# A change to a kernel

A Trainium2 kernel in Tile for eight cores. Each change is traced through the code before it is run; then its result is given, and at the end why.

## The inputs

From the reference program:

~~~python
D_MODEL = 1024
BATCH = 1
SEQ = 512
DEPTH = 2
EPS = 1e-6
HEAD_DIM = 64
MIX_WIDTH = D_MODEL
N_GROUPS = 4
GROUP_WIDTH = MIX_WIDTH // N_GROUPS
POOL_WINDOWS = (2, 4, 8, 16)
POOL_GROUP = GROUP_WIDTH // len(POOL_WINDOWS)
SWA_Q_HEADS = GROUP_WIDTH // HEAD_DIM
SWA_KV_HEADS = 2
SWA_GQA = SWA_Q_HEADS // SWA_KV_HEADS
SWA_WINDOW = 128
SWA_BLOCK = SWA_WINDOW
CONV_WIDTH = 3
DIFF_HEADS = GROUP_WIDTH // HEAD_DIM
DIFF_QK_DIM = HEAD_DIM // 2
DIFF_V_DIM = HEAD_DIM
Q_BLOCK = 128
SPLITS = (GROUP_WIDTH,
          SWA_Q_HEADS * HEAD_DIM, SWA_KV_HEADS * HEAD_DIM, SWA_KV_HEADS * HEAD_DIM,
          GROUP_WIDTH, GROUP_WIDTH, GROUP_WIDTH,
          DIFF_HEADS * 2 * DIFF_QK_DIM, DIFF_HEADS * 2 * DIFF_QK_DIM, DIFF_HEADS * DIFF_V_DIM)
IN_PROJ_WIDTH = sum(SPLITS)
PEER_HEADS = 8
PEER_KEYS = 128
PEER_EXPERTS = PEER_KEYS * PEER_KEYS
PEER_QUERY_DIM = 256
PEER_HALF = PEER_QUERY_DIM // 2
PEER_TOPK = 16
PEER_TOKEN_BLOCK = 128
_drawn_inputs = setup_float32
def setup_float32(seed: int = 0) -> dict:
    key = jax.random.key(0)
    ks = jax.random.split(key, 24)
    nrm = lambda k, shape, scale: jax.random.normal(k, shape, jnp.float32) * scale
    gain = lambda k, shape: 1.0 + 0.02 * jax.random.normal(k, shape, jnp.float32)
    L = DEPTH
    return {
        "x": nrm(ks[0], (BATCH, SEQ, D_MODEL), 1.0),
        "norm1_g": gain(ks[1], (L, D_MODEL)),
        "w_in": nrm(ks[2], (L, D_MODEL, IN_PROJ_WIDTH), D_MODEL ** -0.5),
        "w_pool": nrm(ks[3], (L, len(POOL_WINDOWS), POOL_GROUP, POOL_GROUP), POOL_GROUP ** -0.5),
        "swa_q_norm": gain(ks[4], (L, HEAD_DIM)),
        "swa_k_norm": gain(ks[5], (L, HEAD_DIM)),
        "swa_sinks": nrm(ks[6], (L, SWA_Q_HEADS), 1.0),
        "conv_w": nrm(ks[7], (L, CONV_WIDTH, GROUP_WIDTH), CONV_WIDTH ** -0.5),
        "diff_q_norm": gain(ks[8], (L, DIFF_QK_DIM)),
        "diff_k_norm": gain(ks[9], (L, DIFF_QK_DIM)),
        "lam_q1": nrm(ks[10], (L, DIFF_QK_DIM), 0.1),
        "lam_k1": nrm(ks[11], (L, DIFF_QK_DIM), 0.1),
        "lam_q2": nrm(ks[12], (L, DIFF_QK_DIM), 0.1),
        "lam_k2": nrm(ks[13], (L, DIFF_QK_DIM), 0.1),
        "out_norm_g": gain(ks[14], (L, MIX_WIDTH)),
        "w_out": nrm(ks[15], (L, MIX_WIDTH, D_MODEL), MIX_WIDTH ** -0.5),
        "norm2_g": gain(ks[16], (L, D_MODEL)),
        "w_query": nrm(ks[17], (L, D_MODEL, PEER_HEADS * PEER_QUERY_DIM), D_MODEL ** -0.5),
        "sub_keys": nrm(ks[18], (L, 2, PEER_KEYS, PEER_HALF), PEER_HALF ** -0.5),
        "peer_u": nrm(ks[19], (L, PEER_EXPERTS, D_MODEL), D_MODEL ** -0.5),
        "peer_v": nrm(ks[20], (L, PEER_EXPERTS, D_MODEL), PEER_HEADS ** -0.5),
    }
def setup_float32(seed=0):
    import zlib
    import numpy as np
    out = dict(_drawn_inputs(seed))
    spreads = {}
    factors = {'swa_q_norm': 2.946,
     'swa_k_norm': 2.768,
     'swa_sinks': 8.0,
     'diff_q_norm': 2.854,
     'diff_k_norm': 2.723}
    for name, (base, spread) in spreads.items():
        noise = np.random.default_rng([zlib.crc32(name.encode()), seed]).standard_normal(out[name].shape)
        drawn = base * np.exp(spread * noise) if base else spread * noise
        out[name] = __import__('jax').numpy.asarray(drawn.astype(out[name].dtype))
    for name, factor in factors.items():
        out[name] = (out[name] * factor).astype(out[name].dtype)
    return out
def setup_inputs():
    return {k: jnp.asarray(v).astype(jnp.bfloat16) for k, v in setup_float32(0).items()}
~~~

## The kernel

This version passes the check below. Parts that the changes do not touch are left out, as marked.

~~~python
import math
import numpy as np
import concourse.bass as bass
from concourse import mybir
BF = mybir.dt.bfloat16
F32 = mybir.dt.float32
HF = mybir.dt.float16
U32 = mybir.dt.uint32
OP = mybir.AluOpType
AF = mybir.ActivationFunctionType
AX = mybir.AxisListType
RG = [list(range(8))]
ALL = ("core_a", "core_b", "hbm")
EPS = 1e-6
NEG = -1.0e30
def input_shard_spec():
    return {
        "x": (None, ALL, None),
        "w_query": (None, None, ALL),
        "peer_u": (None, ALL, None),
        "peer_v": (None, ALL, None),
    }
# ... lines 23 to 57 left out
        bs = np.where((dist >= 0) & (dist < 128), -sb * dist, NEG)
        b0 = np.where(j >= 128, bs, NEG)
# ... lines 60 to 69 left out
        per.append(np.concatenate([bs, b0, kd, own, prev], axis=1))
        first.append(own0)
    return shared_arr.astype(np.float32), offs, np.stack(per).astype(np.float32), np.stack(first).astype(np.float16)
CELLS = ((0, 1, 16), (1, 1, 8), (2, 2, 5), (4, 4, 3), (8, 8, 1))
POFF = {"bs": (0, 256), "b0": (256, 256), "kd": (512, 512), "own": (1024, 128), "prev": (1152, 128)}
def kernel(tc, ins, outs):
    nc = tc.nc
    V, S, PE = nc.vector, nc.scalar, nc.tensor
# ... lines 78 to 93 left out
    with tc.tile_pool(name="cst", bufs=1) as cst, \
            tc.tile_pool(name="wk", bufs=1) as wk, \
            tc.tile_pool(name="big", bufs=1) as big, \
            tc.tile_pool(name="psa", bufs=4, space=bass.MemoryType.PSUM) as psa, \
            tc.tile_pool(name="psb", bufs=2, space=bass.MemoryType.PSUM) as psb, \
            tc.manual_schedule():
        def P1(shape, dt=F32):
            return psa.tile(shape, dt, name="p1", tag="p1")
        def P2(shape, dt=F32):
            return psb.tile(shape, dt, name="p2", tag="p2")
        def W(shape, dt, name, bufs=1, tag=None):
            return wk.tile(shape, dt, name=name, tag=tag or name, bufs=bufs)
        def load(out_, in_, eng=None, after=None):
            d = (eng or nc.sync).dma_start(out=out_, in_=in_)
            if after is not None:
                tc.add_manual_dep(d.ins, after.ins.name, mybir.DependencyInfo(mybir.DependencyClass.Sync, mybir.DependencyReason.DATA), reason="paced load")
            return d
        x_nat = wk.tile([64, 1024], BF, name="x_nat", tag="rsnd", bufs=2)
        load(x_nat[:], ins["x"][0])
        sh = cst.tile([128, sh_np.shape[1]], BF, name="sh")
        load(sh[:], sh_d[:])
        def C(k):
            o, n = OFFS[k]
            return sh[:, o:o + n]
        ident = C("ident")
        epsc = cst.tile([128, 1], F32, name="epsc")
        V.memset(epsc[:], EPS)
        g1s, g2s = [], []
        small = [dict(), dict()]
        def load_gain(name, l):
            t = cst.tile([128, 8], BF, name="%s%d_b" % (name, l))
            load(t[:], ins[name][l].rearrange("(c p) -> p c", p=128), S if name == "norm1_g" and l == 0 else None)
            return t
        g1 = [load_gain("norm1_g", 0), None]
        def wi_loads(l):
            t = W([128, 8, 640], BF, "wi")
            src = ins["w_in"][l]
            def sl(j, off):
                return lambda after=None: load(t[:, :, j * 64:j * 64 + 64], src[:, bass.ds(off, 64)].rearrange("(c p) f -> p c f", p=128), after=after)
            return t, [sl(2, kv * 64 + 512), sl(3, uu * 64 + 1792), sl(0, uu * 64 + 256), sl(1, uu * 64 + 1536),
                       sl(7, uu * 64), sl(8, kv * 64 + 640), sl(9, uu * 64 + 2048),
                       sl(4, uu * 64 + 768), sl(5, uu * 64 + 1280), sl(6, uu * 64 + 1024)]
        wi, wl = wi_loads(0)
        for f in wl[:4]:
            f()
        def PC(k):
            o, n = POFF[k]
            return per[:, o:o + n]
        def small_loads(l, eng=None):
            d = {}
            nm = lambda s: "%s%d" % (s, l)
            gq = cst.tile([128, 2], BF, name=nm("gq"))
            V.memset(gq[:], 0.0)
            load(gq[0:64, 0:1], ins["swa_q_norm"][l].unsqueeze(1), eng)
            load(gq[64:96, 0:1], ins["diff_q_norm"][l].unsqueeze(1))
            load(gq[96:128, 0:1], ins["diff_q_norm"][l].unsqueeze(1), eng)
            load(gq[0:64, 1:2], ins["swa_k_norm"][l].unsqueeze(1))
            load(gq[64:96, 1:2], ins["diff_k_norm"][l].unsqueeze(1), eng)
            load(gq[96:128, 1:2], ins["diff_k_norm"][l].unsqueeze(1))
            d["gq"] = gq
            snb = cst.tile([128, 1], BF, name=nm("snb"))
            load(snb[:], ins["swa_sinks"][l][bass.ds(uu, 1)].unsqueeze(0).broadcast_to([128, 1]))
            d["snb"] = snb
            lamv = cst.tile([128, 4, 32], BF, name=nm("lamv"))
            for j, n in enumerate(("lam_q1", "lam_k1", "lam_q2", "lam_k2")):
                load(lamv[:, j, :], ins[n][l].unsqueeze(0).broadcast_to([128, 32]), eng if j % 2 else None)
            d["lamv"] = lamv
            cwb = cst.tile([64, 3], BF, name=nm("cwb"))
            load(cwb[:], ins["conv_w"][l][:, bass.ds(uu * 64, 64)].rearrange("k c -> c k"))
            d["cwb"] = cwb
            wp = cst.tile([64, 64], BF, name=nm("wp"))
            load(wp[:], ins["w_pool"][l][bass.ds(uu, 1)].rearrange("o c d -> c (o d)"))
            d["wp"] = wp
            gyb = cst.tile([128, 2], BF, name=nm("gyb"))
            og = ins["out_norm_g"][l]
            for m in range(4):
                load(gyb[(m % 2) * 64:(m % 2) * 64 + 64, m // 2:m // 2 + 1], og[bass.ds(uu * 64 + m * 256, 64)].unsqueeze(1))
            d["gyb"] = gyb
            skn = cst.tile([128, 2, 128], BF, name=nm("skn"))
            load(skn[:], ins["sub_keys"][l].rearrange("c k h -> k c h"))
            d["skn"] = skn
            return d
        def small_a(l, d):
            nm = lambda s: "%s%d" % (s, l)
            gq = d["gq"]
            g4 = cst.tile([128, 4], F32, name=nm("g4"))
            V.memset(g4[:], 0.0)
            V.tensor_scalar(g4[0:64, 0:1], gq[0:64, 0:1], 64.0 ** -0.5, None, OP.mult)
            V.tensor_scalar(g4[64:96, 1:2], gq[64:96, 0:1], 32.0 ** -0.5, None, OP.mult)
            V.tensor_scalar(g4[96:128, 2:3], gq[96:128, 0:1], 32.0 ** -0.5, None, OP.mult)
            V.tensor_copy(g4[:, 3:4], gq[:, 1:2])
            d["g4"] = g4
            sn = cst.tile([128, 1], F32, name=nm("sn"))
            V.tensor_copy(sn[:], d["snb"][:])
            d["sn"] = sn
        def small_b(l, d):
            nm = lambda s: "%s%d" % (s, l)
            lamv = d["lamv"]
            pr = cst.tile([128, 2, 32], F32, name=nm("lampr"))
            V.tensor_tensor(pr[:], lamv[:, 0::2, :], lamv[:, 1::2, :], OP.mult)
            ls = cst.tile([128, 4], F32, name=nm("lams"))
            V.tensor_reduce(ls[:, 0:2], pr[:], AX.X, OP.add)
            S.activation(ls[:, 2:4], ls[:, 0:2], AF.Exp)
            li = 0.8 - 0.6 * math.exp(-0.3 * l)
            nl = cst.tile([128, 1], F32, name=nm("nlam"))
            V.tensor_tensor(nl[:], ls[:, 3:4], ls[:, 2:3], OP.subtract)
            V.tensor_scalar(nl[:], nl[:], -li, None, OP.add)
            d["nlam"] = nl
            cw = cst.tile([64, 3], F32, name=nm("cw"))
            V.tensor_copy(cw[:], d["cwb"][:])
            dg = cst.tile([64, 3, 64], BF, name=nm("dgw"))
            for k in range(3):
                V.tensor_scalar(dg[:, k, :], ident[0:64, 0:64], cw[:, k:k + 1], None, OP.mult)
            d["dgw"] = dg
        def small_c(l, d):
            nm = lambda s: "%s%d" % (s, l)
            li = 0.8 - 0.6 * math.exp(-0.3 * l)
            gy = cst.tile([128, 2], F32, name=nm("gy"))
            V.tensor_copy(gy[:], d["gyb"][:])
            V.tensor_scalar(gy[64:128, 1:2], d["gyb"][64:128, 1:2], 1.0 - li, None, OP.mult)
            d["gy"] = gy
            ps = P1([128, 2, 128], BF)
            for c in range(2):
                PE.transpose(ps[:, c, :], d["skn"][:, c, :], ident)
            skT = cst.tile([128, 2, 128], BF, name=nm("skT"))
            V.tensor_copy(skT[:], ps[:])
            d["skT"] = skT
        def W2K(name):
            return big.tile([128, 1024], BF, name=name, tag="w2k", bufs=34)
        def wo_loads(l):
            ts, fs = [], []
            for u in range(4):
                for j in range(2):
                    t = W2K("wo")
                    ts.append(t)
                    for h in range(2):
                        r = j * 512 + h * 256 + u * 64
                        fs.append(lambda after=None, t=t, h=h, r=r: load(t[h * 64:h * 64 + 64, :], ins["w_out"][l, r:r + 64, :], after=after))
            return ts, fs
        def load_wq(l, after=None):
            t = W([128, 8, 256], BF, "wq")
            load(t[:], ins["w_query"][l].rearrange("(c p) f -> p c f", p=128), after=after)
            return t
        def load_u(l, k, after=None):
            t = W2K("un")
            load(t[:], ins["peer_u"][l, k * 128:(k + 1) * 128, :], after=after)
            return t
        def load_v(l, k, after=None):
            t = W2K("vt")
            load(t[:], ins["peer_v"][l, k * 128:(k + 1) * 128, :], after=after)
            return t
        def transpose_u(un, k):
            ps = P1([128, 8, 128], BF)
            for c in range(8):
                PE.transpose(ps[:, c, :], un[:, c * 128:(c + 1) * 128], ident)
            t = big.tile([128, 8, 128], BF, name="ut", tag="w2k", bufs=34)
            if k % 2:
                V.tensor_copy(t[:], ps[:])
            else:
                S.copy(t[:], ps[:])
            return t
        def coll(out_, in_, sem_kw=None, **kw):
            with tc.collective(replica_groups=RG, shared_outs=[out_], sems=1) as cc:
                (r,) = cc.sems
                inc = cc.remote_dma_broadcast_einops(out_, in_, remote_sem=r, **kw)
                cc.wait_inc(r, inc, acquire=[out_])
        def rsqrt(dst, src):
            S.activation(dst, src, AF.Ln, bias=epsc[:, 0:1])
            S.activation(dst, dst, AF.Exp, scale=-0.5)
        def warm(n):
            ps = P1([128, 512])
            for _ in range(n):
                PE.matmul(ps[:], lhsT=ident, rhs=sh[:, 0:512], start=True, stop=True)
        def norm_T(x32, g, xa, t0, n):
            sq = W([128, 8, n], BF, "sqn%d" % n)
            S.activation(sq[:], x32[:, :, t0:t0 + n], AF.Square)
            ms = P1([128, n])
            for c in range(8):
                PE.matmul(ms[:], lhsT=C("ones"), rhs=sq[:, c, :], start=(c == 0), stop=(c == 7))
            xg = W([128, 8, n], F32, "xg", bufs=2, tag="rs")
            V.tensor_tensor(xg[:], x32[:, :, t0:t0 + n], g[:].unsqueeze(2).broadcast_to([128, 8, n]), OP.mult)
            rs = W([128, n], F32, "rsn%d" % n)
            rsqrt(rs[:], ms[:])
            xn = W([128, 8, n], HF, "xn%d" % n)
            last = V.tensor_tensor(xn[:], xg[:], rs[:].unsqueeze(1).broadcast_to([128, 8, n]), OP.mult)
            coll(xa[:].rearrange("p c (r t) -> p c r t", r=8)[:, :, :, t0:t0 + n], xn[:], repeat="R p c t -> S p c R t")
            return last
        def new_xa():
            return W([128, 8, 512], HF, "xa")
        xps = P1([128, 8, 64], BF)
        for c in range(8):
            PE.transpose(xps[:, c, :], x_nat[:, c * 128:(c + 1) * 128], ident[0:64, 0:64])
        S.preload_act_table_set("natural_log_exp_and_others")
        x32 = W([128, 8, 64], F32, "x32", bufs=2)
# ... lines 288 to 294 left out
        per = cst.tile([128, per_np.shape[2]], BF, name="per")
        load(per[:], per_d[bass.ds(uu, 1)].rearrange("o p f -> p (o f)"))
        own0 = cst.tile([128, 128], HF, name="own0")
        load(own0[:], first_d[bass.ds(uu, 1)].rearrange("o p f -> p (o f)"))
        sm = small_loads(0, S)
        uns = [load_u(0, k) for k in range(10)]
        wo, wl = wo_loads(0)
        for f in wl:
# ... lines 303 to 307 left out
        tkt = cst.tile([128, 182], U32, name="tkt")
        load(tkt[:], tk_d[:])
        iot = cst.tile([128, 128, 16], BF, name="iot")
        load(iot[:].rearrange("p a b -> p (a b)"), io_d[:])
        zt = cst.tile([128, 16], BF, name="zt")
        V.memset(zt[:], 0.0)
        for l in range(2):
            uts = {}
            def turn(*ks):
                for k in ks:
                    uts[k] = transpose_u(uns[k], k)
            small_a(l, sm)
            if l == 1:
                turn(0, 1, 2)
                small_b(l, sm)
                small_c(l, sm)
                turn(3, 4, 5, 6)
            def proj(c0, m):
                ps = P1([m, 512])
                for c in range(8):
                    last = PE.matmul(ps[:], lhsT=wi[:, c, c0:c0 + m], rhs=xa[:, c, :], start=(c == 0), stop=(c == 7))
                return ps, last
            def sqr(ps):
                sq = W([128, 512], BF, "sq2", bufs=2)
                S.activation(sq[:], ps, AF.Square)
                return sq
            def stat(sq, blk):
                ms = P1([128, 512])
                PE.matmul(ms[:], lhsT=C(blk), rhs=sq[:], start=True, stop=True)
                rs = W([128, 512], F32, "rs", bufs=2)
                rsqrt(rs[:], ms[:])
                return rs
            vt = W([128, 4, 192], HF, "vtok")
            def vproj(n):
                ps = P1([128, 192])
                for c in range(8):
                    PE.matmul(ps[:], lhsT=xa[:, c, n * 128:(n + 1) * 128], rhs=wi[:, c, 448:640], start=(c == 0), stop=(c == 7))
                (V.tensor_copy if n == 0 else S.copy)(vt[:, n, :], ps[:])
            kps, ki = proj(128, 128)
            if l == 1:
                uns += [load_u(1, k, ki) for k in range(10, 16)]
            ksq = sqr(kps[:])
            qps, _ = proj(0, 128)
            qsq = sqr(qps[:])
            krs = stat(ksq, "blkq")
            vproj(0)
            qrs = stat(qsq, "blkq")
            kn = W([128, 512], HF, "kn")
            V.scalar_tensor_tensor(kn[:], kps[:], sm["g4"][:, 3:4], krs[:], OP.mult, OP.mult)
            qn = []
            for j in range(3):
                t = W([128, 512], HF, "qn%d" % j)
                V.scalar_tensor_tensor(t[:], qps[:], sm["g4"][:, j:j + 1], qrs[:], OP.mult, OP.mult)
                qn.append(t)
            vproj(1)
            sps = P2([128, 4, 256])
            for n in range(4):
                PE.matmul(sps[:, n, :], lhsT=ident, rhs=PC("b0" if n == 0 else "bs"), start=True, stop=False)
                k0 = 0 if n == 0 else (n - 1) * 128
                PE.matmul(sps[:, n, 128 if n == 0 else 0:256], lhsT=qn[0][:, n * 128:(n + 1) * 128], rhs=kn[:, k0:(n + 1) * 128], start=False, stop=True)
            mx = W([128, 4], F32, "mx")
            V.tensor_reduce(mx[:], sps[:], AX.X, OP.max)
            nm = W([128, 4], F32, "nm")
            V.tensor_scalar(nm[:], mx[:], sm["sn"][:, 0:1], -1.0, OP.max, OP.mult)
            pb = W([128, 4, 256], HF, "pb", tag="ob")
            se = W([128, 4], F32, "se")
            es = W([128, 4], F32, "es")
            S.activation(es[:], nm[:], AF.Exp, bias=sm["sn"][:, 0:1])
            for n in range(4):
                S.activation(pb[:, n, :], sps[:, n, :], AF.Exp, bias=nm[:, n:n + 1], accum_out=se[:, n:n + 1])
            dws = [None] * 4
            def diff_scores(n):
                nk = (n + 1) * 128
                dps = P1([128, 2, 256]) if n < 2 else P2([128, 2, 512])
                for m in range(2):
                    PE.matmul(dps[:, m, 0:nk], lhsT=C("sel2"), rhs=PC("kd")[:, 0:nk], start=True, stop=False)
                    PE.matmul(dps[:, m, nk - 128:nk], lhsT=ident, rhs=C("tri"), start=False, stop=False)
                    PE.matmul(dps[:, m, 0:nk], lhsT=qn[1 + m][:, n * 128:(n + 1) * 128], rhs=kn[:, 0:nk], start=False, stop=True)
                dm = W([128, 2], F32, "dm", bufs=4)
                V.tensor_reduce(dm[:], dps[:, :, 0:nk], AX.X, OP.max, negate=True)
                pd = W([128, 2, 512], HF, "pd", bufs=4, tag="wr")
                sd = W([128, 2], F32, "sd", bufs=4)
                for m in range(2):
                    S.activation(pd[:, m, 0:nk], dps[:, m, 0:nk], AF.Exp, bias=dm[:, m:m + 1], accum_out=sd[:, m:m + 1])
                dws[n] = (pd, sd)
            def diff_diag(n):
                pd, sd = dws[n]
                rd = W([128, 2], F32, "rd", bufs=4)
                V.reciprocal(rd[:], sd[:])
                V.tensor_tensor(rd[:, 1:2], rd[:, 1:2], sm["nlam"][:], OP.mult)
                dd = W([128, 2, 128], HF, "dd", bufs=4)
                for m in range(2):
                    V.tensor_scalar(dd[:, m, :], ident, rd[:, m:m + 1], None, OP.mult)
                dws[n] = (pd, dd)
            diff_scores(0)
            diff_scores(1)
            diff_scores(3)
            vproj(2)
            vproj(3)
            if l == 0:
                small_b(l, sm)
            hc, _ = proj(256, 128)
            cs = W([64, 512], F32, "cs", bufs=2, tag="ai")
            S.copy(cs[:], hc[64:128, :])
            zc = W([64, 514], HF, "zc")
            bps, _ = proj(384, 64)
            bs = W([64, 512], F32, "bsb", bufs=2, tag="ai")
            S.copy(bs[:], bps[:])
            V.tensor_tensor(es[:], es[:], se[:], OP.add)
            V.reciprocal(es[:], es[:])
            db = W([128, 4, 128], HF, "db")
            for n in range(4):
                V.tensor_scalar(db[:, n, :], ident, es[:, n:n + 1], None, OP.mult)
            diff_scores(2)
            V.memset(zc[:, 0:2], 0.0)
            V.tensor_tensor(zc[:, 2:514], hc[0:64, :], cs[:], OP.mult)
            dps2 = P1([64, 512])
            for n in range(4):
                PE.matmul(dps2[:, n * 128:(n + 1) * 128], lhsT=vt[:, n, 0:64], rhs=own0[:] if n == 0 else PC("own"), start=True, stop=(n == 0))
                if n:
                    PE.matmul(dps2[:, n * 128:(n + 1) * 128], lhsT=vt[:, n - 1, 0:64], rhs=PC("prev"), start=False, stop=True)
            dpl = W([64, 512], HF, "dpl")
            S.copy(dpl[:], dps2[:])
            wtb = W([128, 4, 2, 128], HF, "wtb", tag="ws")
            tps = P2([128, 4, 2, 128])
            for n in range(4):
                for j in range(2):
                    PE.matmul(tps[:, n, j, :], lhsT=pb[:, n, j * 128:(j + 1) * 128], rhs=db[:, n, :], start=True, stop=True)
            diff_diag(0)
            diff_diag(1)
            V.tensor_copy(wtb[:, 0:2], tps[:, 0:2])
            S.copy(wtb[:, 2:4], tps[:, 2:4])
            diff_diag(3)
            diff_diag(2)
            y0 = P1([128, 512])
            PE.matmul(y0[0:64, :], lhsT=sm["wp"][:], rhs=dpl[:], start=True, stop=True)
            y1 = P1([128, 512])
            for k in range(3):
                PE.matmul(y1[0:64, :], lhsT=sm["dgw"][:, k, :], rhs=zc[:, k:k + 512], start=(k == 0), stop=(k == 2))
            wds = {}
            def diff_tr(n):
                pd, dd = dws[n]
                tp = P1([128, 4, 128])
                for kb in range(n + 1):
                    for m in range(2):
                        PE.matmul(tp[:, kb, :], lhsT=pd[:, m, kb * 128:(kb + 1) * 128], rhs=dd[:, m, :], start=(m == 0), stop=(m == 1))
                wd = W([128, 4, 128], HF, "wd", bufs=2)
                (V.tensor_copy if n % 2 else S.copy)(wd[:, 0:n + 1, :], tp[:, 0:n + 1, :])
                wds[n] = wd
            def diff_pv(n):
                for kb in range(n + 1):
                    PE.matmul(y1[64:128, n * 128:(n + 1) * 128], lhsT=vt[:, kb, 128:192], rhs=wds[n][:, kb, :], start=(kb == 0), stop=(kb == n))
            ysb = W([128, 2, 512], F32, "ysb", tag="oa")
            yn = W([128, 8, 2, 64], HF, "yn", bufs=2, tag="rr")
            def ystat(j, c0, c1):
                sq = W([128, 512], BF, "sq2", bufs=2)
                S.activation(sq[:, c0:c1], ysb[:, j, c0:c1], AF.Square)
                ms = P1([128, 512])
                PE.matmul(ms[:, c0:c1], lhsT=C("blk6"), rhs=sq[:, c0:c1], start=True, stop=True)
                rs = W([128, 512], F32, "rs", bufs=2)
                rsqrt(rs[:, c0:c1], ms[:, c0:c1])
                V.scalar_tensor_tensor(yn[:, c0 // 64:c1 // 64, j, :], ysb[:, j, c0:c1].rearrange("p (s t) -> p s t", t=64), sm["gy"][:, j:j + 1],
                                       rs[:, c0:c1].rearrange("p (s t) -> p s t", t=64), OP.mult, OP.mult)
            diff_tr(0)
            diff_tr(1)
            for n in range(4):
                js = (1,) if n == 0 else (0, 1)
                for j in js:
                    PE.matmul(y0[64:128, n * 128:(n + 1) * 128], lhsT=vt[:, n - 1 + j, 64:128], rhs=wtb[:, n, j, :], start=(j == js[0]), stop=(j == 1))
            if l == 0:
                small_c(l, sm)
            V.tensor_copy(ysb[:, 0, :], y0[:])
            diff_pv(0)
            diff_pv(1)
            diff_tr(3)
            V.tensor_tensor(ysb[0:64, 1, :], y1[0:64, :], bs[:], OP.mult)
            diff_tr(2)
            V.tensor_copy(ysb[64:128, 1, 0:256], y1[64:128, 0:256])
            ystat(0, 0, 512)
            diff_pv(3)
            diff_pv(2)
            V.tensor_copy(ysb[64:128, 1, 256:512], y1[64:128, 256:512])
            ystat(1, 0, 256)
            ystat(1, 256, 512)
            yr = W([128, 8, 128], HF, "yr", bufs=2, tag="rr")
            coll(yr[:], yn[:].rearrange("p s j t -> p s (j t)"), rearrange="R p S f -> S p R f")
            turn(*((0, 1, 2, 3) if l == 0 else (7, 8, 9, 10)))
            ops = P1([128, 8, 64])
            for c in range(8):
                for u in range(4):
                    for j in range(2):
                        PE.matmul(ops[:, c, :], lhsT=wo[u * 2 + j][:, c * 128:(c + 1) * 128], rhs=yr[:, 2 * u, j * 64:(j + 1) * 64],
                                  start=(u == 0 and j == 0), stop=(u == 3 and j == 1))
            xm = W([128, 8, 64], F32, "xm")
            V.tensor_tensor(xm[:], ops[:], x32[:], OP.add)
            xa = new_xa()
            norm_T(xm, g2[l], xa, 0, 64)
            turn(*(range(4, 12) if l == 0 else range(11, 16)))
            if l == 0:
                warm(2)
            else:
                xmh = W([128, 8, 64], BF, "xmh", tag="qn0")
                V.tensor_copy(xmh[:], xm[:])
                xml = W([128, 8, 64], BF, "xml", tag="qn1")
                V.tensor_tensor(xml[:], xm[:], xmh[:], OP.subtract)
                xrp = P2([128, 8, 128])
                for c in range(8):
                    PE.matmul(xrp[0:64, c, :], lhsT=xmh[:, c, :], rhs=ident, start=True, stop=True)
                for c in range(8):
                    PE.matmul(xrp[64:128, c, :], lhsT=xml[:, c, :], rhs=ident, start=True, stop=True)
                xr = W([128, 1024], BF, "xr", tag="rs", bufs=2)
                V.tensor_copy(xr[:], xrp[:].rearrange("p c d -> p (c d)"))
                warm(2)
            S.preload_act_table(AF.Gelu)
            qT = W([128, 2, 4, 8, 16], HF, "qT")
            for c2 in range(2):
                ps = P1([128, 512])
                for c in range(8):
                    PE.matmul(ps[:], lhsT=wq[:, c, c2 * 128:(c2 + 1) * 128], rhs=xa[:, c, :], start=(c == 0), stop=(c == 7))
                (S.copy if c2 == 0 else V.tensor_copy)(qT[:, c2].rearrange("p i r t -> p r i t"), ps[:].rearrange("p (r i t) -> p r i t", r=8, i=4))
            gl = W([128, 16, 8, 4, 16], BF, "gl")
            vts = []
            if l == 0:
                wi, wl = wi_loads(1)
            def hidden(k):
                ps = P1([128, 512])
                for c in range(8):
                    last = PE.matmul(ps[:], lhsT=uts[k][:, c, :], rhs=xa[:, c, :], start=(c == 0), stop=(c == 7))
                vts.append(load_v(l, k, last))
                if l == 0 and k < 10:
                    wl[k](last)
                S.activation(gl[:, k].rearrange("p r i t -> p (r i t)"), ps[:], AF.Gelu)
            hidden(0)
            sk = P2([128, 4, 2, 128])
            for i in range(4):
                for c2 in range(2):
                    PE.matmul(sk[:, i, c2, :], lhsT=qT[:, c2, i].rearrange("p r t -> p (r t)"), rhs=sm["skT"][:, c2, :], start=True, stop=True)
            ske = W([128, 8, 128], F32, "ske", tag="oa")
            v16 = W([128, 2, 4, 16], F32, "v16")
            tmp = W([128, 128], F32, "tkt1", bufs=2)
            for i in range(4):
                V.scalar_tensor_tensor(ske[:, 2 * i:2 * i + 2].bitcast(U32), sk[:, i].bitcast(U32), 0xFFFFFF80,
                                       tkt[:, 0:128].unsqueeze(1).broadcast_to([128, 2, 128]), OP.bitwise_and, OP.bitwise_or)
                for c2 in range(2):
                    src = ske[:, 2 * i + c2, :]
                    V.max(v16[:, c2, i, 0:8], src)
                    tmp = W([128, 128], F32, "tkt1", bufs=2)
                    V.match_replace(tmp[:], v16[:, c2, i, 0:8], src, -3.0e38)
                    V.max(v16[:, c2, i, 8:16], tmp[:])
            for k in range(1, 6):
                hidden(k)
                if l == 0 and k < 5:
                    turn(11 + k)
            ixi = W([128, 2, 4, 16], U32, "ixi")
            V.tensor_scalar(ixi[:], v16[:].bitcast(U32), 127, None, OP.bitwise_and)
            ixf = W([128, 8, 16], BF, "ixf")
            V.tensor_copy(ixf[:], ixi[:].rearrange("p c g k -> p (c g) k"))
            ixw = W([128, 8, 16, 16], BF, "ixw", bufs=2, tag="ai")
            S.copy(ixw[:], ixf[:].unsqueeze(3).broadcast_to([128, 8, 16, 16]))
            cd = W([128, 4, 54], F32, "cd")
            o = 0
            for a0, na, nb_ in CELLS:
                V.tensor_tensor(cd[:, :, o:o + na * nb_].rearrange("p g (a b) -> p g a b", a=na),
                                v16[:, 0, :, a0:a0 + na].unsqueeze(3).broadcast_to([128, 4, na, nb_]),
                                v16[:, 1, :, 0:nb_].unsqueeze(2).broadcast_to([128, 4, na, nb_]), OP.add)
                o += na * nb_
            V.scalar_tensor_tensor(cd[:].bitcast(U32), cd[:].bitcast(U32), 0xFFFFFF00,
                                   tkt[:, 128:182].unsqueeze(1).broadcast_to([128, 4, 54]), OP.bitwise_and, OP.bitwise_or)
            bv = W([128, 4, 16], F32, "bv")
            for i in range(4):
                V.max(bv[:, i, 0:8], cd[:, i, :])
                tmp = W([128, 54], F32, "tkt2", bufs=2)
                V.match_replace(tmp[:], bv[:, i, 0:8], cd[:, i, :], -3.0e38)
                V.max(bv[:, i, 8:16], tmp[:])
            ab = W([128, 2, 4, 16], U32, "ab")
            V.tensor_scalar(ab[:, 0], bv[:].bitcast(U32), 4, 15, OP.logical_shift_right, OP.bitwise_and)
# ... lines 584 to 589 left out
            S.activation(th[:], yv[:], AF.Tanh, scale=0.5)
            eq = W([128, 8, 16, 16], BF, "eq", bufs=2, tag="ai")
            V.tensor_tensor(eq[:], C("iot16").rearrange("p (x k) -> p x k", x=16).unsqueeze(1).broadcast_to([128, 8, 16, 16]),
                            abf[:].unsqueeze(2).broadcast_to([128, 8, 16, 16]), OP.is_equal)
            V.tensor_tensor(eq[:], eq[:], ixw[:], OP.mult)
            pay = W([128, 3, 4, 16], BF, "pay")
            for h in (8, 4, 2):
                V.tensor_tensor(eq[:, :, 0:h], eq[:, :, 0:h], eq[:, :, h:2 * h], OP.add)
            V.tensor_tensor(pay[:, 0:2].rearrange("p c g k -> p (c g) k"), eq[:, :, 0], eq[:, :, 1], OP.add)
            dn = W([128, 4, 16], F32, "dn")
            V.tensor_scalar(dn[:], th[:], -1.0, 1.0, OP.mult, OP.add)
            V.reciprocal(dn[:], dn[:])
            ge = W([128, 4, 16], F32, "ge")
# ... lines 603 to 620 left out
            def onehots(i):
                oa = W([128, 128, 16], BF, "oa")
                ob = W([128, 128, 16], BF, "ob")
                V.tensor_tensor(oa[:], iot[:], sl[:, 0, i].unsqueeze(1).broadcast_to([128, 128, 16]), OP.is_equal)
                V.tensor_tensor(ob[:], iot[:], sl[:, 1, i].unsqueeze(1).broadcast_to([128, 128, 16]), OP.is_equal)
                V.tensor_tensor(ob[:], ob[:], sl[:, 2, i].unsqueeze(1).broadcast_to([128, 128, 16]), OP.mult)
                oab[i] = (oa, ob)
            wrs = {}
            def spread(i):
                oa, ob = oab[i]
                ws = W([128, 8, 16, 16], BF, "ws")
                for q4 in range(4):
                    wp_ = P1([128, 4, 128])
                    for t4 in range(4):
                        t = q4 * 4 + t4
                        PE.matmul(wp_[:, t4, :], lhsT=ob[:, :, t], rhs=oa[:, :, t], start=True, stop=True)
                    S.copy(ws[:, :, :, q4 * 4:q4 * 4 + 4].rearrange("p s l t -> p t s l"), wp_[:].rearrange("p t (s l) -> p t s l", s=8))
                wr = W([128, 8, 16, 16], BF, "wr", bufs=4)
                coll(wr[:].rearrange("p r l t -> p r (l t)"), ws[:].rearrange("p s l t -> p s (l t)"), rearrange="R p S f -> S p R f")
                wrs[i] = wr
            ais = {}
            def gated(i):
                ai = W([128, 16, 8, 16], BF, "ai", bufs=2)
                for h in range(2):
                    V.tensor_tensor(ai[:, h * 8:h * 8 + 8], gl[:, h * 8:h * 8 + 8, :, i, :],
                                    wrs[i][:, :, h * 8:h * 8 + 8, :].rearrange("p r l t -> p l r t"), OP.mult)
                ais[i] = ai
# ... lines 648 to 724 left out
            def hook0():
                spread(2)
                gated(1)
                S.preload_act_table_set("natural_log_exp_and_others")
                onehots(3)
# ... lines 730 to 747 left out
~~~

## The check

Each version is built for the chip and then run in the instruction-level simulator with its race detector on. The run must end, and the outputs must be finite and agree with the reference within bounds. A version can fail by a data race, a semaphore race, a deadlock, NaN or inf, wrong values, a read of memory that it has not written, or a refusal by the build. The simulator fills memory that was never written with NaN and refuses most reads of bytes that still belong to an earlier tile. Tile gives a tile its slot at its first write; tiles of one tag take their slots in the order in which the code first writes them, while other ready work may be reordered; a deadlock over slots is found when the kernel is built. The race detector takes semaphore waits and drains, with what follows from them, as order. Queue order serves between TensorE's matmuls and transposes, except in the row-tile case below; on another engine it does not order a compute instruction's write after an earlier compute instruction's read, whatever the distance. It also counts as data races, when nothing orders them, two engines on one PSUM bank and 32-partition quadrant, reads included; two matmuls from different row tiles of one tiling mode into one bank and quadrant; and two Pool instructions in which different Q7 cores both read or both write the same 16 partitions, the cores being counted from each operand's start partition. A wait on an engine's compute instruction covers its earlier compute instructions. Most reads of SBUF or PSUM bytes last written under another tensor's name are refused, padding included.

## Change 1, to the kernel above

~~~diff
--- before.py
+++ after.py
@@ -133,24 +133,27 @@
             return t, [sl(2, kv * 64 + 512), sl(3, uu * 64 + 1792), sl(0, uu * 64 + 256), sl(1, uu * 64 + 1536),
                        sl(7, uu * 64), sl(8, kv * 64 + 640), sl(9, uu * 64 + 2048),
                        sl(4, uu * 64 + 768), sl(5, uu * 64 + 1280), sl(6, uu * 64 + 1024)]
+        def gq_loads(l, eng=None):
+            gq = cst.tile([128, 2], BF, name="gq%d" % l)
+            V.memset(gq[:], 0.0)
+            load(gq[0:64, 0:1], ins["swa_q_norm"][l].unsqueeze(1), eng)
+            load(gq[64:96, 0:1], ins["diff_q_norm"][l].unsqueeze(1), eng)
+            load(gq[96:128, 0:1], ins["diff_q_norm"][l].unsqueeze(1), eng)
+            load(gq[0:64, 1:2], ins["swa_k_norm"][l].unsqueeze(1), eng)
+            load(gq[64:96, 1:2], ins["diff_k_norm"][l].unsqueeze(1), eng)
+            load(gq[96:128, 1:2], ins["diff_k_norm"][l].unsqueeze(1), eng)
+            return gq
+        gq0 = gq_loads(0, S)
         wi, wl = wi_loads(0)
         for f in wl[:4]:
             f()
         def PC(k):
             o, n = POFF[k]
             return per[:, o:o + n]
-        def small_loads(l, eng=None):
+        def small_loads(l, eng=None, gq=None):
             d = {}
             nm = lambda s: "%s%d" % (s, l)
-            gq = cst.tile([128, 2], BF, name=nm("gq"))
-            V.memset(gq[:], 0.0)
-            load(gq[0:64, 0:1], ins["swa_q_norm"][l].unsqueeze(1), eng)
-            load(gq[64:96, 0:1], ins["diff_q_norm"][l].unsqueeze(1))
-            load(gq[96:128, 0:1], ins["diff_q_norm"][l].unsqueeze(1), eng)
-            load(gq[0:64, 1:2], ins["swa_k_norm"][l].unsqueeze(1))
-            load(gq[64:96, 1:2], ins["diff_k_norm"][l].unsqueeze(1), eng)
-            load(gq[96:128, 1:2], ins["diff_k_norm"][l].unsqueeze(1))
-            d["gq"] = gq
+            d["gq"] = gq or gq_loads(l)
             snb = cst.tile([128, 1], BF, name=nm("snb"))
             load(snb[:], ins["swa_sinks"][l][bass.ds(uu, 1)].unsqueeze(0).broadcast_to([128, 1]))
             d["snb"] = snb
@@ -296,7 +299,7 @@
         load(per[:], per_d[bass.ds(uu, 1)].rearrange("o p f -> p (o f)"))
         own0 = cst.tile([128, 128], HF, name="own0")
         load(own0[:], first_d[bass.ds(uu, 1)].rearrange("o p f -> p (o f)"))
-        sm = small_loads(0, S)
+        sm = small_loads(0, S, gq0)
         uns = [load_u(0, k) for k in range(10)]
         wo, wl = wo_loads(0)
         for f in wl:
@@ -321,7 +324,7 @@
                 turn(0, 1, 2)
                 small_b(l, sm)
                 small_c(l, sm)
-                turn(3, 4, 5, 6)
+                turn(3, 4)
             def proj(c0, m):
                 ps = P1([m, 512])
                 for c in range(8):
@@ -331,27 +334,27 @@
                 sq = W([128, 512], BF, "sq2", bufs=2)
                 S.activation(sq[:], ps, AF.Square)
                 return sq
-            def stat(sq, blk):
-                ms = P1([128, 512])
-                PE.matmul(ms[:], lhsT=C(blk), rhs=sq[:], start=True, stop=True)
-                rs = W([128, 512], F32, "rs", bufs=2)
-                rsqrt(rs[:], ms[:])
-                return rs
             vt = W([128, 4, 192], HF, "vtok")
             def vproj(n):
                 ps = P1([128, 192])
                 for c in range(8):
                     PE.matmul(ps[:], lhsT=xa[:, c, n * 128:(n + 1) * 128], rhs=wi[:, c, 448:640], start=(c == 0), stop=(c == 7))
-                (V.tensor_copy if n == 0 else S.copy)(vt[:, n, :], ps[:])
+                V.tensor_copy(vt[:, n, :], ps[:])
             kps, ki = proj(128, 128)
             if l == 1:
                 uns += [load_u(1, k, ki) for k in range(10, 16)]
             ksq = sqr(kps[:])
             qps, _ = proj(0, 128)
             qsq = sqr(qps[:])
-            krs = stat(ksq, "blkq")
+            msp = P2([128, 2, 512])
+            def stat(sq, j):
+                PE.matmul(msp[:, j, :], lhsT=C("blkq"), rhs=sq[:], start=True, stop=True)
+                rs = W([128, 512], F32, "rs", bufs=2)
+                rsqrt(rs[:], msp[:, j, :])
+                return rs
+            krs = stat(ksq, 0)
             vproj(0)
-            qrs = stat(qsq, "blkq")
+            qrs = stat(qsq, 1)
             kn = W([128, 512], HF, "kn")
             V.scalar_tensor_tensor(kn[:], kps[:], sm["g4"][:, 3:4], krs[:], OP.mult, OP.mult)
             qn = []
@@ -360,21 +363,6 @@
                 V.scalar_tensor_tensor(t[:], qps[:], sm["g4"][:, j:j + 1], qrs[:], OP.mult, OP.mult)
                 qn.append(t)
             vproj(1)
-            sps = P2([128, 4, 256])
-            for n in range(4):
-                PE.matmul(sps[:, n, :], lhsT=ident, rhs=PC("b0" if n == 0 else "bs"), start=True, stop=False)
-                k0 = 0 if n == 0 else (n - 1) * 128
-                PE.matmul(sps[:, n, 128 if n == 0 else 0:256], lhsT=qn[0][:, n * 128:(n + 1) * 128], rhs=kn[:, k0:(n + 1) * 128], start=False, stop=True)
-            mx = W([128, 4], F32, "mx")
-            V.tensor_reduce(mx[:], sps[:], AX.X, OP.max)
-            nm = W([128, 4], F32, "nm")
-            V.tensor_scalar(nm[:], mx[:], sm["sn"][:, 0:1], -1.0, OP.max, OP.mult)
-            pb = W([128, 4, 256], HF, "pb", tag="ob")
-            se = W([128, 4], F32, "se")
-            es = W([128, 4], F32, "es")
-            S.activation(es[:], nm[:], AF.Exp, bias=sm["sn"][:, 0:1])
-            for n in range(4):
-                S.activation(pb[:, n, :], sps[:, n, :], AF.Exp, bias=nm[:, n:n + 1], accum_out=se[:, n:n + 1])
             dws = [None] * 4
             def diff_scores(n):
                 nk = (n + 1) * 128
@@ -399,45 +387,61 @@
                 for m in range(2):
                     V.tensor_scalar(dd[:, m, :], ident, rd[:, m:m + 1], None, OP.mult)
                 dws[n] = (pd, dd)
+            sps = P2([128, 4, 256])
+            for n in range(4):
+                PE.matmul(sps[:, n, :], lhsT=ident, rhs=PC("b0" if n == 0 else "bs"), start=True, stop=False)
+                k0 = 0 if n == 0 else (n - 1) * 128
+                PE.matmul(sps[:, n, 128 if n == 0 else 0:256], lhsT=qn[0][:, n * 128:(n + 1) * 128], rhs=kn[:, k0:(n + 1) * 128], start=False, stop=True)
+            mx = W([128, 4], F32, "mx")
+            nm = W([128, 4], F32, "nm")
+            pb = W([128, 4, 256], HF, "pb", tag="ob")
+            se = W([128, 4], F32, "se")
+            es = W([128, 4], F32, "es")
+            for h in (0, 2):
+                V.tensor_reduce(mx[:, h:h + 2], sps[:, h:h + 2], AX.X, OP.max)
+                V.tensor_scalar(nm[:, h:h + 2], mx[:, h:h + 2], sm["sn"][:, 0:1], -1.0, OP.max, OP.mult)
+                for n in (h, h + 1):
+                    S.activation(pb[:, n, :], sps[:, n, :], AF.Exp, bias=nm[:, n:n + 1], accum_out=se[:, n:n + 1])
+            S.activation(es[:], nm[:], AF.Exp, bias=sm["sn"][:, 0:1])
             diff_scores(0)
             diff_scores(1)
             diff_scores(3)
             vproj(2)
             vproj(3)
-            if l == 0:
-                small_b(l, sm)
-            hc, _ = proj(256, 128)
-            cs = W([64, 512], F32, "cs", bufs=2, tag="ai")
-            S.copy(cs[:], hc[64:128, :])
-            zc = W([64, 514], HF, "zc")
-            bps, _ = proj(384, 64)
-            bs = W([64, 512], F32, "bsb", bufs=2, tag="ai")
-            S.copy(bs[:], bps[:])
+            diff_scores(2)
             V.tensor_tensor(es[:], es[:], se[:], OP.add)
             V.reciprocal(es[:], es[:])
             db = W([128, 4, 128], HF, "db")
             for n in range(4):
                 V.tensor_scalar(db[:, n, :], ident, es[:, n:n + 1], None, OP.mult)
-            diff_scores(2)
-            V.memset(zc[:, 0:2], 0.0)
-            V.tensor_tensor(zc[:, 2:514], hc[0:64, :], cs[:], OP.mult)
+            hc, _ = proj(256, 128)
+            cs = W([64, 512], F32, "cs", bufs=2, tag="ai")
+            S.copy(cs[:], hc[64:128, :])
             dps2 = P1([64, 512])
             for n in range(4):
                 PE.matmul(dps2[:, n * 128:(n + 1) * 128], lhsT=vt[:, n, 0:64], rhs=own0[:] if n == 0 else PC("own"), start=True, stop=(n == 0))
                 if n:
                     PE.matmul(dps2[:, n * 128:(n + 1) * 128], lhsT=vt[:, n - 1, 0:64], rhs=PC("prev"), start=False, stop=True)
+            if l == 0:
+                small_b(l, sm)
+            zc = W([64, 514], HF, "zc")
+            V.memset(zc[:, 0:2], 0.0)
+            V.tensor_tensor(zc[:, 2:514], hc[0:64, :], cs[:], OP.mult)
             dpl = W([64, 512], HF, "dpl")
-            S.copy(dpl[:], dps2[:])
+            V.tensor_copy(dpl[:], dps2[:])
             wtb = W([128, 4, 2, 128], HF, "wtb", tag="ws")
             tps = P2([128, 4, 2, 128])
             for n in range(4):
                 for j in range(2):
                     PE.matmul(tps[:, n, j, :], lhsT=pb[:, n, j * 128:(j + 1) * 128], rhs=db[:, n, :], start=True, stop=True)
+            bps, _ = proj(384, 64)
             diff_diag(0)
             diff_diag(1)
+            diff_diag(3)
             V.tensor_copy(wtb[:, 0:2], tps[:, 0:2])
             S.copy(wtb[:, 2:4], tps[:, 2:4])
-            diff_diag(3)
+            bs = W([64, 512], F32, "bsb", bufs=2, tag="ai")
+            S.copy(bs[:], bps[:])
             diff_diag(2)
             y0 = P1([128, 512])
             PE.matmul(y0[0:64, :], lhsT=sm["wp"][:], rhs=dpl[:], start=True, stop=True)
@@ -451,7 +455,7 @@
                 for kb in range(n + 1):
                     for m in range(2):
                         PE.matmul(tp[:, kb, :], lhsT=pd[:, m, kb * 128:(kb + 1) * 128], rhs=dd[:, m, :], start=(m == 0), stop=(m == 1))
-                wd = W([128, 4, 128], HF, "wd", bufs=2)
+                wd = W([128, 4, 128], HF, "wd", bufs=4)
                 (V.tensor_copy if n % 2 else S.copy)(wd[:, 0:n + 1, :], tp[:, 0:n + 1, :])
                 wds[n] = wd
             def diff_pv(n):
@@ -459,9 +463,7 @@
                     PE.matmul(y1[64:128, n * 128:(n + 1) * 128], lhsT=vt[:, kb, 128:192], rhs=wds[n][:, kb, :], start=(kb == 0), stop=(kb == n))
             ysb = W([128, 2, 512], F32, "ysb", tag="oa")
             yn = W([128, 8, 2, 64], HF, "yn", bufs=2, tag="rr")
-            def ystat(j, c0, c1):
-                sq = W([128, 512], BF, "sq2", bufs=2)
-                S.activation(sq[:, c0:c1], ysb[:, j, c0:c1], AF.Square)
+            def ystat(j, c0, c1, sq):
                 ms = P1([128, 512])
                 PE.matmul(ms[:, c0:c1], lhsT=C("blk6"), rhs=sq[:, c0:c1], start=True, stop=True)
                 rs = W([128, 512], F32, "rs", bufs=2)
@@ -476,22 +478,27 @@
                     PE.matmul(y0[64:128, n * 128:(n + 1) * 128], lhsT=vt[:, n - 1 + j, 64:128], rhs=wtb[:, n, j, :], start=(j == js[0]), stop=(j == 1))
             if l == 0:
                 small_c(l, sm)
+            diff_tr(3)
+            diff_tr(2)
             V.tensor_copy(ysb[:, 0, :], y0[:])
+            V.tensor_tensor(ysb[0:64, 1, :], y1[0:64, :], bs[:], OP.mult)
+            sq0 = W([128, 512], BF, "sq2", bufs=2)
+            S.activation(sq0[:], y0[:], AF.Square)
             diff_pv(0)
             diff_pv(1)
-            diff_tr(3)
-            V.tensor_tensor(ysb[0:64, 1, :], y1[0:64, :], bs[:], OP.mult)
-            diff_tr(2)
-            V.tensor_copy(ysb[64:128, 1, 0:256], y1[64:128, 0:256])
-            ystat(0, 0, 512)
             diff_pv(3)
             diff_pv(2)
-            V.tensor_copy(ysb[64:128, 1, 256:512], y1[64:128, 256:512])
-            ystat(1, 0, 256)
-            ystat(1, 256, 512)
+            sq1 = W([128, 512], BF, "sq2", bufs=2)
+            S.activation(sq1[0:64, :], ysb[0:64, 1, :], AF.Square)
+            for h in range(2):
+                S.activation(sq1[64:128, h * 256:h * 256 + 256], y1[64:128, h * 256:h * 256 + 256], AF.Square)
+                V.tensor_copy(ysb[64:128, 1, h * 256:h * 256 + 256], y1[64:128, h * 256:h * 256 + 256])
+                if h == 0:
+                    ystat(0, 0, 512, sq0)
+                ystat(1, h * 256, h * 256 + 256, sq1)
             yr = W([128, 8, 128], HF, "yr", bufs=2, tag="rr")
             coll(yr[:], yn[:].rearrange("p s j t -> p s (j t)"), rearrange="R p S f -> S p R f")
-            turn(*((0, 1, 2, 3) if l == 0 else (7, 8, 9, 10)))
+            turn(*((0, 1, 2, 3) if l == 0 else (5, 6, 7, 8)))
             ops = P1([128, 8, 64])
             for c in range(8):
                 for u in range(4):
@@ -502,7 +509,7 @@
             V.tensor_tensor(xm[:], ops[:], x32[:], OP.add)
             xa = new_xa()
             norm_T(xm, g2[l], xa, 0, 64)
-            turn(*(range(4, 12) if l == 0 else range(11, 16)))
+            turn(*(range(4, 12) if l == 0 else range(9, 14)))
             if l == 0:
                 warm(2)
             else:
@@ -556,8 +563,8 @@
                     V.max(v16[:, c2, i, 8:16], tmp[:])
             for k in range(1, 6):
                 hidden(k)
-                if l == 0 and k < 5:
-                    turn(11 + k)
+                if k < (5 if l == 0 else 3):
+                    turn((11 if l == 0 else 13) + k)
             ixi = W([128, 2, 4, 16], U32, "ixi")
             V.tensor_scalar(ixi[:], v16[:].bitcast(U32), 127, None, OP.bitwise_and)
             ixf = W([128, 8, 16], BF, "ixf")
~~~

### Trace

1. The diff, in order.
   - Gain loads: new `gq_loads(l, eng)`, called as `gq0 = gq_loads(0, S)` before `wi_loads(0)`. All six layer 0 loads go on the Scalar queue. `small_loads` gains `gq=None` and uses `gq or gq_loads(l)`.
   - Layer 1 turns: `turn(3, 4)`, later (5..8), (9..13), then 14 and 15 after `hidden(1)` and `hidden(2)`. Tag `w2k`, P1 banks.
   - `stat` writes halves of a P2 tile `msp`; every `vproj` copy is on Vector.
   - `sps` is emitted later and reduced in two halves.
   - `diff_scores(2)`, `db`, `hc`, `small_b`, `zc`, `dpl`, `bps`, `bs` are reordered; `dpl` moves to Vector.
   - `wd` goes from 2 to 4 buffers; `diff_tr(3)` and `diff_tr(2)` now precede all `diff_pv`.
   - Squares are read from PSUM (`sq0` from `y0`, the upper half of `sq1` from `y1`); `ystat` takes `sq`.

2. Gain loads. Does `gq0` have all bytes written under its name? `V.memset(gq[:], 0.0)` covers [128, 2]. The loads cover rows 0-63, 64-95 and 96-127 of column 0, then the same of column 1. Each load overwrites memset bytes of the same tile, a dependency Tile tracks. The tile name "gq0" is unchanged, and `cst`, `ins` and `load` exist at the new call. `gq or gq_loads(l)` tests a tile's truth value. A plain object is true, and one with a length of 128 is too. Were it false, the code would only load gq a second time. Layer 1 passes no gq, so `gq_loads(1)` runs on the sync queue. Its caller is in the left-out lines, but the first two parameters keep their places.

3. Layer 1 turns. Is each `uts[k]` present before `hidden(k)`? The sets are 0-2, 3-4, 5-8, 9-13, then k=1 gives 14 and k=2 gives 15; k=3 fails `k < 3`. `hidden(0)` to `hidden(2)` use 0, 1, 2. Layer 0 keeps 11+k for k=1..4, that is 12-15. `uns[10..15]` are appended after `proj(128, 128)`, before turn(9..13), so the indices exist.

4. Slots of `w2k`. Each turn replaces one `un` by one `ut`, since the last reader of `un` is the PE transpose that feeds the copy. After the append, un plus ut is 16, wo is 8: 24, plus one transient. During `hidden(1)` and `hidden(2)` wo's readers are done, and 16 plus 3 `vt` remain. Even all 16 `vt` give 32 plus one, under 34. Delayed turns therefore cannot fill the tag.

5. `msp`. [128, 2, 512] fp32 is 4 KiB, as `sps` and `tps` are. `msp[:, 0, :]` and `msp[:, 1, :]` are separate 2 KiB banks, each with one `start=True, stop=True` matmul of 512 columns. PE may write bank 1 while Scalar's Ln reads bank 0; the banks differ, so there is no collision. `krs` and `qrs` take the two `rs` slots. In P2 order the tiles are msp, sps, dps(3), dps(2), tps. dps(3) needs msp's readers, the two Ln activations, which are earlier. dps(2) needs sps's exps, also earlier. tps needs dps(3)'s exps, earlier. No cycle.

6. Halved softmax. `sps[:, 0:2]` is 2 x 256 x 4 = 2 KiB, exactly bank 0; `sps[:, 2:4]` is bank 1. For h=0 Vector reduces bank 0, writes `mx[:, 0:2]` and `nm[:, 0:2]`; Scalar then reads bank 0 for n=0,1. Meanwhile Vector may reduce bank 1. For h=2 the same happens with columns 2-3. `es` reads all of `nm` after both halves, so no unwritten column is read. `se` gets four separate columns from `accum_out`, and the addition `es + se` comes later on Vector.

7. P1 slots, four of them, in emission order. kps, qps live; vproj(0) is a third and is released by its Vector copy; kn and the qn tiles release kps and qps; vproj(1), dps(0), dps(1), vproj(2), vproj(3) all have their readers emitted next to them. Then `hc`, then `dps2`: two live. zc and dpl are emitted before `bps`, so hc and dps2 have only earlier readers by then. `bs` precedes `y0`. Next y0, y1, tp(0), tp(1): four, both tp released by the wd copies inside `diff_tr`. In layer 0 `small_c` takes a third, released by the skT copy. `diff_tr(3)` and `diff_tr(2)` make at most four with y0 and y1. `ystat(0)` comes after both readers of y0, so y1 and ms fit.

8. Could four `diff_tr` before any `diff_pv` deadlock on `wd`? With two slots, wd(3) would wait for `diff_pv(0)`, which PE issues later than tp(2)'s matmuls. The diff sets `bufs=4`, so 0, 1, 3, 2 each have a slot, and the next layer's wait on pv matmuls already emitted. The cost is 2 x 1 KiB per partition. The total cannot be formed, because `combine` and other tiles are left out; the growth is small.

9. `small_b` in layer 0 now follows dps2's matmuls. Its outputs are `nlam` and `dgw`. `diff_diag(0)` reads `nlam` later, and y1's convolution reads `dgw` later still. `db` is written before tps; `zc` is complete (memset of 0:2, product in 2:514) before y1. `cs` then `bs` still take tag `ai` in that order.

10. Two engines on one bank: Vector copies `y0` to `ysb` while Scalar squares `y0`. Nothing in data flow orders two reads, and the Trainium skill's PSUM page says that reads against reads collide. Is there an order? Tile serializes any same-bank pair of two engines within a tensor, and both operands are views of y0's one tile, so a semaphore separates them. For y1 the same rule covers Scalar's square of `y1[64:128, 0:256]`, Vector's copy of it, and Scalar's next square of columns 256-511. It also covers Vector's read of `y1[0:64, :]` against `diff_pv(0)` writing rows 64-127.

11. Values of the squares. `y0` rows 0-63 come from `wp`, rows 64-127 from all four n of the window products; both precede `sq0`. `sq1[0:64, :]` reads `ysb[0:64, 1, :]`, written by `V.tensor_tensor` before. `sq1[64:128]` is written in two 256-column pieces, each before its `ystat(1, ...)`, whose matmul reads just those columns on 128 partitions. The fp32 values squared are those copied to `ysb`. pv(3) and pv(2) finish before any read of rows 64-127. Each pv column group closes before the next `start=True`, which clears bits only.

12. Tag `sq2`, two slots: ksq, qsq, sq0, sq1. sq0 waits for ksq's `stat` matmul, sq1 for qsq's; both are earlier. Three `rs` tiles of `ystat` follow; the third waits for the first's `scalar_tensor_tensor`, emitted earlier. `yn` is filled for j=0 over 0-511, j=1 over 0-255 and 256-511, so `coll` sends a complete tile.

13. Operands: Scalar and Vector read PSUM and write SBUF, partition starts are 0 or 64, and Vector takes one PSUM input in `V.tensor_tensor(ysb[0:64, 1, :], y1[0:64, :], bs[:], OP.mult)`. `sm["sn"][:, 0:1]` stays an SBUF scalar that starts at partition 0. All are legal.

14. Weighing. No fault was found. The riskiest new access is the pair of reads of `y0` and `y1` by Scalar and Vector, closed by Tile's same-bank serialization within one tile. The slot risk is closed by `wd = W([128, 4, 128], HF, "wd", bufs=4)`. Remaining doubt lies in the 2 KiB of growth and the left-out callers. The forecast is that the version passes.

Verdict before the run: it passes the check (chance of passing: 87 in 100).

### Result

The version passed the check.

## Why change 1 passed

A near version deadlocked:

~~~text
concourse.bass_interp.DeadlockException: Deadlock detected!
Tile wd_575 (needed by I-576, InstTensorCopy from kernel.py::455) is waiting for a slot of tag 'wd' (without tag= or offset=, a tile's tag is its name) of pool 'wk' (bufs=2); all of that tag's slots are held by wd_542, wd_549.
If the tiles on a line above must be live at the same time, raise bufs= for their tag or give some of them another tag.
Core 0, ins I-585, InstTensorCopy from kernel.py::455 deadlocked waiting for instruction I-576, InstTensorCopy from kernel.py::455 to start in instruction I-585
[cut]
~~~

From that version to this one (the hunks that bear on the fault; 6 others are left out):

~~~diff
--- before.py
+++ after.py
@@ -452,5 +456,5 @@
                     for m in range(2):
                         PE.matmul(tp[:, kb, :], lhsT=pd[:, m, kb * 128:(kb + 1) * 128], rhs=dd[:, m, :], start=(m == 0), stop=(m == 1))
-                wd = W([128, 4, 128], HF, "wd", bufs=2)
+                wd = W([128, 4, 128], HF, "wd", bufs=4)
                 (V.tensor_copy if n % 2 else S.copy)(wd[:, 0:n + 1, :], tp[:, 0:n + 1, :])
                 wds[n] = wd
~~~

The riskiest move is emitting `diff_tr(3)` and `diff_tr(2)` ahead of every `diff_pv`. In code order all four `wd` tiles are then first written before any is read by a `diff_pv` matmul. `wd = W([128, 4, 128], HF, "wd", bufs=4)` gives each its own slot, so no copy waits for a later reader.

The near version differs there by `bufs=2`. Its message, raised while the kernel was being built, says wd_575 waits while wd_542 and wd_549 hold all slots. Counting tiles and instructions in the printed layer 0 order makes these the tiles of `diff_tr(0)` and `diff_tr(1)`, with I-576 the copy of `diff_tr(3)` and I-585 that of `diff_tr(2)`. I-585 waits for I-576 to start, as tiles of one tag are first written in code order.

The closing link is cut from the message. Likely: wd_542 is freed by `diff_pv(0)`, which writes `y1[64:128, ...]`. It must wait for `V.tensor_tensor(ysb[0:64, 1, :], y1[0:64, :], bs[:], OP.mult)`, which reads the same tile's bank. That Vector instruction stands behind I-576.

The deciding rule, slots limited to `bufs`, comes from the message. In the kernel before the change two slots sufficed because `diff_pv(0)` and `diff_pv(1)` preceded `diff_tr(3)`.

On a chip. No chip run of this version is shown, and a pass in the simulator leaves that open.

The trace in hindsight. The forecast was right. Step 8 decided it: four transposes before any `diff_pv`, closed by `bufs=4`. One detail of step 1 is false: `sps` is not emitted later. Only the definitions of `diff_scores` and `diff_diag`, which emit nothing, now stand before it; its matmuls still follow `vproj(1)` and precede `diff_scores(0)`, and nothing in the forecast rests on this. Step 8's account of the two-slot case is incomplete. "PE issues later than tp(2)'s matmuls" makes no cycle alone, since those matmuls do not need the third `wd`. The likely missing link is the Vector read of `y1[0:64, :]`, which step 10 does order against `diff_pv(0)`. The recounts hold: two more `wd` tiles add 2 x 1 KiB, and P1 holds at most four tiles. Step 4 leaned on left-out loads of layer 1's first ten `un` tiles, and step 8 left the space total open. The pass settles slots and space for this build, and the two-engine reads of `y0` and `y1` for the simulator.

To carry over. When producers of one tag are moved ahead of that tag's first readers, count the tiles written before the first release against `bufs`, and follow the releasing instruction's own waits back to the engine that performs the blocked write.
